# A change to a kernel

A Trainium2 kernel in Tile for eight cores. Each change is traced through the code before it is run; then its result is given, and at the end why.

## The inputs

From the reference program:

~~~python
D_MODEL = 2048
BATCH = 1
SEQ = 256
DEPTH = 2
Q_BLOCK = 128
HALF_WIDTH = D_MODEL // 2
HEAD_DIM_SB = 128
N_HEADS_SB = HALF_WIDTH // HEAD_DIM_SB
N_HEADS_DSA = 16
HEAD_DIM_DSA = HALF_WIDTH // N_HEADS_DSA
N_HEADS_IDX = 8
HEAD_DIM_IDX = 64
TOPK_MAX = 256
N_HEADS_DIL = 16
HEAD_DIM_DIL = D_MODEL // N_HEADS_DIL
DILATED_CONFIGS = ((128, 1), (512, 4), (2048, 16))
N_BUCKETS = 32
BUCKET_MAX_DIST = 2048
N_BIAS_HEADS = 16
D_FF = 4 * D_MODEL
N_EVEN = (DEPTH + 1) // 2
N_ODD = DEPTH // 2
DN_ALPHA = (2 * DEPTH) ** 0.25
DN_BETA = (8 * DEPTH) ** -0.25
LN_EPS = 1e-5
NEG = -1e30
EVEN_WIDTHS = (HALF_WIDTH, HALF_WIDTH, HALF_WIDTH,
               HALF_WIDTH, HALF_WIDTH, HALF_WIDTH,
               N_HEADS_IDX * HEAD_DIM_IDX, HEAD_DIM_IDX,
               N_HEADS_IDX)
EVEN_IN = sum(EVEN_WIDTHS)
ODD_IN = 3 * N_HEADS_DIL * HEAD_DIM_DIL
kernel_name = 'hybrid_stickbreak_dsa_dilated_deepnorm'
_drawn_inputs = setup_float32
def setup_float32(seed: int = 0) -> dict:
    key = jax.random.key(0)
    ks = jax.random.split(key, 12)
    f32 = jnp.float32
    even_scale = np.concatenate([
        np.ones(2 * HALF_WIDTH), np.full(HALF_WIDTH, DN_BETA),
        np.ones(2 * HALF_WIDTH), np.full(HALF_WIDTH, DN_BETA),
        np.ones(N_HEADS_IDX * HEAD_DIM_IDX + HEAD_DIM_IDX + N_HEADS_IDX)]).astype(np.float32)
    odd_scale = np.concatenate([np.ones(2 * D_MODEL), np.full(D_MODEL, DN_BETA)]).astype(np.float32)
    x = jax.random.normal(ks[0], (BATCH, SEQ, D_MODEL), f32)
    even_w_in = jax.random.normal(ks[1], (N_EVEN, D_MODEL, EVEN_IN), f32) * (D_MODEL ** -0.5) * jnp.asarray(even_scale)
    even_w_out = jax.random.normal(ks[2], (N_EVEN, 2 * HALF_WIDTH, D_MODEL), f32) * ((2 * HALF_WIDTH) ** -0.5 * DN_BETA)
    odd_w_in = jax.random.normal(ks[3], (N_ODD, D_MODEL, ODD_IN), f32) * (D_MODEL ** -0.5) * jnp.asarray(odd_scale)
    odd_w_out = jax.random.normal(ks[4], (N_ODD, D_MODEL, D_MODEL), f32) * (D_MODEL ** -0.5 * DN_BETA)
    rel_bias = jax.random.normal(ks[5], (N_BUCKETS, N_BIAS_HEADS), f32) * 0.5
    ln_mix_g = 1.0 + 0.05 * jax.random.normal(ks[6], (DEPTH, D_MODEL), f32)
    ln_mix_b = 0.02 * jax.random.normal(ks[7], (DEPTH, D_MODEL), f32)
    ffn_w1 = jax.random.normal(ks[8], (DEPTH, D_MODEL, D_FF), f32) * (D_MODEL ** -0.5 * DN_BETA)
    ffn_w2 = jax.random.normal(ks[9], (DEPTH, D_FF, D_MODEL), f32) * (D_FF ** -0.5 * DN_BETA)
    ln_ffn_g = 1.0 + 0.05 * jax.random.normal(ks[10], (DEPTH, D_MODEL), f32)
    ln_ffn_b = 0.02 * jax.random.normal(ks[11], (DEPTH, D_MODEL), f32)
    return {'x': x, 'even_w_in': even_w_in, 'even_w_out': even_w_out,
            'odd_w_in': odd_w_in, 'odd_w_out': odd_w_out, 'rel_bias': rel_bias,
            'ln_mix_g': ln_mix_g, 'ln_mix_b': ln_mix_b, 'ffn_w1': ffn_w1, 'ffn_w2': ffn_w2,
            'ln_ffn_g': ln_ffn_g, 'ln_ffn_b': ln_ffn_b}
def setup_float32(seed=0):
    import zlib
    import numpy as np
    out = dict(_drawn_inputs(seed))
    spreads = {}
    factors = {'rel_bias': 2.79}
    for name, (base, spread) in spreads.items():
        noise = np.random.default_rng([zlib.crc32(name.encode()), seed]).standard_normal(out[name].shape)
        drawn = base * np.exp(spread * noise) if base else spread * noise
        out[name] = __import__('jax').numpy.asarray(drawn.astype(out[name].dtype))
    for name, factor in factors.items():
        out[name] = (out[name] * factor).astype(out[name].dtype)
    return out
def setup_inputs():
    return {k: jnp.asarray(v).astype(jnp.bfloat16) for k, v in setup_float32(0).items()}
~~~

## The kernel

This version passes the check below.

~~~python
import math
import ml_dtypes
import numpy as np
import concourse.bass as bass
from concourse import mybir
BF = mybir.dt.bfloat16
F32 = mybir.dt.float32
ALU = mybir.AluOpType
ACT = mybir.ActivationFunctionType
AX = mybir.AxisListType
GROUPS = [list(range(8))]
ALL8 = ("core_a", "core_b", "hbm")
NEG = -1e30
TAKEN = -3e38
ALPHA = 4.0 ** 0.25
EPS = 1e-5
def input_shard_spec():
    return {
        "ffn_w1": (None, None, ALL8),
        "ffn_w2": (None, ALL8, None),
        "odd_w_out": (None, ALL8, None),
    }
def _bucket(dist):
    d_f = np.maximum(dist, 1).astype(np.float32)
    large = 16 + (np.log(d_f / np.float32(16)) / np.float32(math.log(2048 / 16)) * np.float32(16)).astype(np.int32)
    large = np.minimum(large, 31)
    return np.where(dist < 16, dist, large)
def _constants():
    i = np.arange(128)
    s, t = i[:, None], i[None, :]
    c = np.arange(256)[None, :]
    b = np.zeros((128, 1056), np.float32)
    b[:, 0:128] = np.eye(128)
    b[:, 128:256] = np.eye(128)[::-1]
    b[:, 256:272] = (s % 16) == np.arange(16)[None, :]
    b[:, 272:400] = np.where(s >= t, NEG, 0.0)
    b[:, 400:528] = np.where(s >= t, -1.0, 0.0)
    b[:, 528:784] = np.where(c > 128 + s, NEG, 0.0)
    b[:, 784:912] = np.where(s // 8 == t // 8, 1.0 / 2048, 0.0)
    b[:, 912:1056] = np.arange(144)[None, :] == 8 * (s % 16) + 7
    m = np.arange(384)
    d = 255 - m
    onehot = (_bucket(np.maximum(d, 0))[None, :] == np.arange(32)[:, None]).astype(np.float32)
    count = (d <= 128).astype(np.float64) + (d % 4 == 0) + (d % 16 == 0)
    lncount = np.where((d >= 0) & (count > 0), np.log(np.maximum(count, 1)), NEG)
    rows = np.zeros((2, 768), np.float32)
    rows[:, 0:384] = np.where(d >= 0, 0.0, NEG)
    rows[:, 384:768] = lncount
    return b.astype(ml_dtypes.bfloat16), onehot.astype(ml_dtypes.bfloat16), rows
def kernel(tc, ins, outs):
    nc = tc.nc
    out = outs[0]
    V, S, T, G, D = nc.vector, nc.scalar, nc.tensor, nc.gpsimd, nc.sync
    cb, coh, crows = _constants()
    cb_d = nc.inline_tensor(cb, name="cb")
    coh_d = nc.inline_tensor(coh, name="coh")
    crows_d = nc.inline_tensor(crows, name="crows")
    rvec_d = nc.dram_tensor("rvec", [3, 2, 384], BF)
    pid = D.partition_id()
    vpid = V.partition_id()
    S.preload_act_table_set("natural_log_exp_and_others")
    import contextlib
    with contextlib.ExitStack() as es:
        const = es.enter_context(tc.sbuf_pool(name="const", bufs=1))
        wp = es.enter_context(tc.sbuf_pool(name="wp", bufs=1))
        act = es.enter_context(tc.sbuf_pool(name="act", bufs=1))
        pmm = es.enter_context(tc.psum_pool(name="pmm", bufs=3))
        pat = es.enter_context(tc.psum_pool(name="pat", bufs=3))
        psm = es.enter_context(tc.psum_pool(name="psm", bufs=2))
        wdmas = []
        last_pe, after = [None], [None]
        SYNC = mybir.DependencyInfo(mybir.DependencyClass.Sync, mybir.DependencyReason.DATA)
        def wload(dst, src, depth=3):
            i = D.dma_start(out=dst, in_=src)
            if len(wdmas) >= depth:
                tc.add_manual_dep(i.ins, wdmas[-depth].ins.name, SYNC, reason="keep the DMA queues short")
            for gate in (last_pe[0], after[0]):
                if gate is not None:
                    tc.add_manual_dep(i.ins, gate.ins.name, SYNC, reason="load between exchanges")
            wdmas.append(i)
            return i
        def MM(*args, **kw):
            last_pe[0] = T.matmul(*args, **kw)
        def T_(shape, dt, name, bufs=None, tag=None):
            return act.tile(shape, dt, name=name, tag=tag or name, bufs=bufs)
        cbt = const.tile([128, 272], BF, name="cbt")
        S.dma_start(out=cbt[:], in_=cb_d[:, 0:272])
        ident, anti, sel = cbt[:, 0:128], cbt[:, 128:256], cbt[:, 256:272]
        xin = wp.tile([128, 2, 2048], BF, name="xin", tag="big", bufs=10)
        for h in range(2):
            for q in range(2):
                D.dma_start(out=xin[:, h, q * 1024:(q + 1) * 1024],
                            in_=ins["x"][0, h * 128:(h + 1) * 128, q * 1024:(q + 1) * 1024])
        win = ins["even_w_in"][0]
        wI = wp.tile([128, 16, 136], BF, name="wI")
        wD = wp.tile([128, 16, 384], BF, name="wD", tag="wq", bufs=2)
        wB = wp.tile([128, 16, 384], BF, name="wB", tag="wq", bufs=2)
        def cols(src, start, n, k0, k1):
            return src[k0 * 128:k1 * 128, bass.ds(start, n)].rearrange("(a p) f -> p a f", p=128)
        wload(wI[:, :, 0:64], cols(win, 6144 + pid * 64, 64, 0, 16))
        wload(wI[:, :, 64:136], win[:, 6656:6728].rearrange("(a p) f -> p a f", p=128))
        oht = const.tile([32, 384], BF, name="oht")
        S.dma_start(out=oht[:], in_=coh_d[:, :])
        rowst = const.tile([2, 768], F32, name="rowst")
        S.dma_start(out=rowst[:], in_=crows_d[:, :])
        relt = const.tile([32, 2], BF, name="relt")
        D.dma_start(out=relt[:], in_=ins["rel_bias"][:, bass.ds(pid * 2, 2)])
        cct = const.tile([128, 784], BF, name="cct")
        D.dma_start(out=cct[:], in_=cb_d[:, 272:1056])
        negm, causal = cct[:, 0:128], cct[:, 256:512]
        gbt = const.tile([128, 128], BF, name="gbt")
        for j, n in enumerate(("ln_mix_g", "ln_mix_b", "ln_ffn_g", "ln_ffn_b")):
            G.dma_start(out=gbt[j * 32:(j + 1) * 32, :], in_=ins[n][:, :].rearrange("l (k p) -> (l k) p", p=128))
        ones = const.tile([128, 128], F32, name="ones")
        negO = const.tile([128, 128], F32, name="negO")
        negL = const.tile([128, 128], F32, name="negL")
        same = const.tile([128, 128], F32, name="same")
        alphaI = const.tile([128, 128], F32, name="alphaI")
        G.tensor_copy(same[:], cct[:, 512:640])
        G.tensor_scalar(out=alphaI[:], in0=ident, scalar1=ALPHA, scalar2=None, op0=ALU.mult)
        place = cct[:, 640:784]
        gbrow = const.tile([128, 2, 256], BF, name="gbrow")
        G.memset(ones[:], 1.0 / 2048)
        G.memset(negO[:], -1.0)
        G.tensor_copy(negL[:], cct[:, 128:256])
        ones, negO, negL = ones[:], negO[:], negL[:]
        for base, w in ((0, wB), (3072, wD)):
            for j in range(3):
                for q in range(2):
                    wload(w[:, q * 8:q * 8 + 8, j * 128:(j + 1) * 128],
                          cols(win, base + 1024 * j + pid * 128, 128, q * 8, q * 8 + 8))
        wout0 = ins["even_w_out"][0]
        wO0 = wp.tile([128, 2, 2048], BF, name="wO0")
        wload(wO0[:, 0, :], wout0[bass.ds(pid * 128, 128), :])
        wload(wO0[:, 1, :], wout0[bass.ds(pid * 128 + 1024, 128), :])
        W = {}
        pending = []
        def queue_ffn(l):
            w1, w2 = ins["ffn_w1"][l], ins["ffn_w2"][l]
            for q in range(4):
                for e in range(2):
                    def emit(q=q, e=e):
                        if e == 0:
                            W[f"w1{l}", q] = wp.tile([128, 16, 256], BF, name=f"w1_{l}_{q}", tag="big", bufs=10)
                        wload(W[f"w1{l}", q][:, e * 8:e * 8 + 8, :],
                              w1[e * 1024:e * 1024 + 1024, q * 256:q * 256 + 256].rearrange("(a p) f -> p a f", p=128), 2)
                    pending.append((f"w1{l}", emit))
            for q in range(4):
                for e in range(2):
                    def emit(q=q, e=e):
                        if e == 0:
                            W[f"w2{l}", q] = wp.tile([128, 8, 512], BF, name=f"w2_{l}_{q}", tag="big", bufs=10)
                        wload(W[f"w2{l}", q][:, e * 4:e * 4 + 4, :],
                              w2[e * 512:e * 512 + 512, q * 512:q * 512 + 512].rearrange("(a p) f -> p a f", p=128), 2)
                    pending.append((f"w2{l}", emit))
        queue_ffn(0)
        win1 = ins["odd_w_in"][0]
        for q in range(2):
            for j in range(3):
                def emit(q=q, j=j):
                    if j == 0:
                        W["in1", q] = wp.tile([128, 8, 768], BF, name=f"wI1{q}", tag="wq", bufs=2)
                    wload(W["in1", q][:, :, j * 256:(j + 1) * 256], cols(win1, j * 2048 + pid * 256, 256, q * 8, q * 8 + 8), 2)
                pending.append(("in1", emit))
        for e in range(2):
            def emit(e=e):
                if e == 0:
                    W["out1"] = wp.tile([128, 2, 2048], BF, name="wO1")
                wload(W["out1"][:, e, :], ins["odd_w_out"][0][e * 128:(e + 1) * 128, :], 2)
            pending.append(("out1", emit))
        queue_ffn(1)
        hold = set()
        dma_clock = [30000]
        def emit_weight(n=1):
            for _ in range(n):
                if pending and (n == 1 or not hold):
                    pending.pop(0)[1]()
        def need(key):
            while any(k == key for k, _ in pending):
                emit_weight()
        def pump(clock):
            while pending and not hold and dma_clock[0] <= clock + 1700:
                emit_weight()
                dma_clock[0] = max(dma_clock[0], clock) + 1650
        eps = const.tile([128, 1], F32, name="eps")
        V.memset(eps[:], EPS)
        gb = const.tile([128, 128], F32, name="gb")
        hank = const.tile([128, 2, 3, 256], BF, name="hank")
        def ln_gb(which, l):
            o = (0 if which == "mix" else 64) + l * 16
            return gb[:, o:o + 16], gb[:, o + 32:o + 48]
        def tables():
            gbp = psm.tile([128, 128], BF, name="gbp", tag="sm")
            T.transpose(gbp[:], gbt[:], ident)
            S.activation(gb[:], gbp[:], ACT.Copy)
            rp = psm.tile([2, 384], F32, name="rp", tag="sm")
            MM(rp[:], relt[:], oht[:], start=True, stop=True)
            rf = T_([2, 384], F32, "rf", tag="hrelu", bufs=2)
            rv = T_([2, 3, 384], BF, "rv", tag="hrelu", bufs=2)
            V.tensor_tensor(out=rv[:, 0, :], in0=rp[:], in1=rowst[:, 0:384], op=ALU.add)
            V.tensor_tensor(out=rf[:], in0=rp[:], in1=rowst[:, 384:768], op=ALU.add)
            V.tensor_copy(rv[:, 1, :], rf[:])
            V.tensor_tensor(out=rv[:, 2, :], in0=rf[:], in1=rv[:, 1, :], op=ALU.subtract)
            G.dma_start(out=rvec_d[:, :, :].rearrange("c h m -> h c m"), in_=rv[:])
            hankel(0)
        def hankel(c):
            for j in range(2):
                row = rvec_d[c, j:j + 1, 0:256]
                i = (D if c else G).dma_start(out=hank[:, j, c, :], in_=bass.AP(row.tensor, row.offset, [[1, 128], [1, 256]]))
                if c:
                    tc.add_manual_dep(i.ins, last_pe[0].ins.name, SYNC, reason="after the first attention")
        idle = const.tile([128, 512], BF, name="idle")
        V.memset(idle[:], 0.0)
        def warm(n):
            ps = psm.tile([128, 512], F32, name="warm", tag="sm")
            for _ in range(n):
                T.matmul(ps[:], idle[:, 0:128], idle[:], start=True, stop=True)
        xT = [None, None]
        xres = [None, None]
        def fm(ps, xs, w):
            for k in range(16):
                MM(ps, w(k), xs(k), start=(k == 0), stop=(k == 15))
        def tm(ps, xs, w):
            for k in range(16):
                MM(ps, xs(k), w(k), start=(k == 0), stop=(k == 15))
        def mm_tile(shape):
            return pmm.tile(shape, F32, name="mm", tag="mm")
        def gather(dst, src, pattern, h):
            with tc.collective(replica_groups=GROUPS, shared_outs=[dst], sems=1, stream=f"s{h}") as cc:
                (r,) = cc.sems
                n = cc.remote_dma_broadcast_einops(dst, src, remote_sem=r, repeat=pattern)
                cc.wait_inc(r, n, acquire=[dst])
        PASS = 66
        QUARTERS = [(0, 512), (512, 512), (1024, 512), (1536, 512)]
        def scatter(h, tile_of, hold_at, pieces=QUARTERS, evac="act"):
            recv, parts = [], []
            for n, (c, w) in enumerate(pieces):
                if n == hold_at:
                    hold.add(h)
                recv.append(T_([128, w], BF, f"recv{h}{n}", tag=f"recv{h}{c // 512}{c % 512}"))
                part = T_([128, w], BF, f"part{h}", bufs=4) if w == 512 else T_([128, w], BF, f"tail{h}", tag="m_tail", bufs=2)
                ps = yield from tile_of(n, c, w)
                if evac == "dve":
                    last = V.tensor_copy(part[:], ps[:])
                else:
                    last = S.activation(part[:], ps[:], ACT.Copy)
                parts.append(part)
            with tc.collective(replica_groups=GROUPS, shared_outs=[r[:] for r in recv], sems=len(pieces), stream=f"s{h}") as cc:
                for q, r in enumerate(recv):
                    n = cc.remote_dma_broadcast_einops(r[:], parts[q][:], remote_sem=cc.sems[q], rearrange="R (S a) f -> S (R a) f")
                    cc.wait_inc(cc.sems[q], n, acquire=[r[:]])
            return recv, last
        def exchange_ln(h, which, l, tile_of, hold_at):
            recv, last = yield from scatter(h, tile_of, hold_at)
            if (which, l, h) == ("mix", 0, 1):
                warm(10)
            hold.discard(h)
            after[0] = last
            emit_weight(3 if (which, l, h) == ("mix", 0, 0) else 4)
            hold.add(h)
            yield 0, (3000 if which == "ffn" else 3900 if (l, h) != (0, 1) else 4400), 0
            ps = psm.tile([128, 16, 16], F32, name="lnps", tag="sm")
            for k in range(16):
                MM(ps[:, k, :], recv[k // 4][:, (k % 4) * 128:(k % 4 + 1) * 128], sel, start=True, stop=True)
            xp = T_([128, 16, 16], F32, f"xp{h}")
            st = T_([128, 32], F32, f"st{h}")
            sq = T_([128, 16, 16], F32, "sq", bufs=1)
            with tc.high_priority():
                V.scalar_tensor_tensor(out=xp[:], in0=xres[h][:], scalar=ALPHA, in1=ps[:].rearrange("p k a -> p a k"), op0=ALU.mult, op1=ALU.add)
                V.tensor_reduce(out=st[:, 0:16], in_=xp[:], axis=AX.X, op=ALU.add)
                S.activation(sq[:], xp[:], ACT.Square)
                V.tensor_reduce(out=st[:, 16:32], in_=sq[:], axis=AX.X, op=ALU.add)
            yield 400, 1900, 0
            sp = psm.tile([128, 32], F32, name="stps", tag="sm")
            MM(sp[:], ones, st[:], start=True, stop=True)
            mv = T_([128, 48], F32, f"mv{h}")
            g, b = ln_gb(which, l)
            xb = T_([128, 16, 16], BF, f"xb{h}")
            with tc.high_priority():
                S.activation(mv[:, 32:48], sp[:, 0:16], ACT.Square)
                V.tensor_copy(mv[:, 0:16], sp[:, 0:16])
                V.tensor_tensor(out=mv[:, 16:32], in0=sp[:, 16:32], in1=mv[:, 32:48], op=ALU.subtract)
                S.activation(mv[:, 32:48], mv[:, 16:32], ACT.Ln, bias=eps[:])
                S.activation(mv[:, 32:48], mv[:, 32:48], ACT.Exp, scale=-0.5)
                V.tensor_tensor(out=xp[:], in0=xp[:], in1=mv[:, 0:16].unsqueeze(2).to_broadcast([128, 16, 16]), op=ALU.subtract)
                V.tensor_tensor(out=xp[:], in0=xp[:], in1=g.unsqueeze(1).to_broadcast([128, 16, 16]), op=ALU.mult)
                V.tensor_tensor(out=xp[:], in0=xp[:], in1=mv[:, 32:48].unsqueeze(2).to_broadcast([128, 16, 16]), op=ALU.mult)
                after[0] = V.tensor_tensor(out=xb[:], in0=xp[:], in1=b.unsqueeze(1).to_broadcast([128, 16, 16]), op=ALU.add)
            done.add(f"ln{h}")
            r = T_([128, 16, 16], F32, f"xres{h}", bufs=2)
            G.tensor_tensor(out=r[:], in0=xp[:], in1=b.unsqueeze(1).to_broadcast([128, 16, 16]), op=ALU.add)
            xres[h] = r
            full = T_([128, 8, 256], BF, f"xfull{h}")
            gather(full[:], xb[:].rearrange("p a k -> p (a k)"), "R p f -> S p R f", h)
            v = full[:].rearrange("p r (a k) -> p (r a) k", k=16)
            xT[h] = lambda k: v[:, :, k]
            hold.discard(h)
            yield 100, 5000, 1
        def finish_ln(h, tile_of):
            rows = xres[h][:].rearrange("p a (g e) -> p e (a g)", e=2)
            pieces = QUARTERS[:3] + [(1536, 256), (1792, 256)]
            recv, _ = yield from scatter(h, tile_of, None, pieces)
            ps = psm.tile([128, 256], F32, name="fin", tag="sm")
            for e in range(2):
                MM(ps[:, e * 128:(e + 1) * 128], rows[:, e, :], alphaI[:], start=(e == 0), stop=False)
            yield 530, 2500, 0
            for g in range(8):
                q = min(g // 2, 3) if g < 7 else 4
                o = g * 256 - pieces[q][0]
                MM(ps[:], place[:, 7 - g:135 - g], recv[q][:, o:o + 256], start=False, stop=(g == 7))
            st = T_([128, 2], F32, f"fst{h}")
            sq = T_([128, 256], F32, "sq", bufs=1)
            with tc.high_priority():
                V.tensor_reduce(out=st[:, 0:1], in_=ps[:], axis=AX.X, op=ALU.add)
                S.activation(sq[:], ps[:], ACT.Square, accum_out=st[:, 1:2])
            yield 1056, 900, 0
            sp = psm.tile([128, 2], F32, name="fstp", tag="sm")
            MM(sp[:], same[:], st[:], start=True, stop=True)
            mv = T_([128, 4], F32, f"fmv{h}")
            t = T_([128, 256], F32, f"xp{h}")
            o = T_([128, 256], BF, f"xb{h}")
            with tc.high_priority():
                V.tensor_copy(mv[:, 0:2], sp[:])
                V.scalar_tensor_tensor(out=mv[:, 2:3], in0=mv[:, 0:1], scalar=mv[:, 0:1], in1=mv[:, 1:2], op0=ALU.mult, op1=ALU.subtract)
                S.activation(mv[:, 3:4], mv[:, 2:3], ACT.Ln, scale=-1.0, bias=eps[:])
                S.activation(mv[:, 3:4], mv[:, 3:4], ACT.Exp, scale=-0.5)
                V.scalar_tensor_tensor(out=t[:], in0=ps[:], scalar=mv[:, 0:1], in1=gbrow[:, 0, :], op0=ALU.subtract, op1=ALU.mult)
                V.scalar_tensor_tensor(out=o[:], in0=t[:], scalar=mv[:, 3:4], in1=gbrow[:, 1, :], op0=ALU.mult, op1=ALU.add)
            full = T_([128, 8, 256], BF, f"xfull{h}")
            dst = out[0, h * 128:(h + 1) * 128, :].rearrange("(r a) (g c) -> (a g) r c", r=8, g=8)
            with tc.collective(replica_groups=GROUPS, shared_outs=[full[0:64], full[64:128]], sems=2, stream=f"s{h}") as cc:
                for q in range(2):
                    p = slice(q * 64, q * 64 + 64)
                    n = cc.remote_dma_broadcast_einops(full[p], o[p, :], remote_sem=cc.sems[q], repeat="R p f -> S p R f")
                    cc.wait_inc(cc.sems[q], n, acquire=[full[p]])
            for q in range(2):
                D.dma_start(out=dst[q * 64:q * 64 + 64], in_=full[q * 64:q * 64 + 64])
            yield 100, 0, 0
        def late_tables():
            hankel(1)
            hankel(2)
            for n, name in enumerate(("ln_ffn_g", "ln_ffn_b")):
                row = ins[name][1:2, 0:256]
                i = D.dma_start(out=gbrow[:, n, :], in_=bass.AP(row.tensor, row.offset, [[0, 16], [256, 8], [1, 256]]))
                tc.add_manual_dep(i.ins, last_pe[0].ins.name, SYNC, reason="after the first attention")
        def out_tiles(oTs, w, after_ln=False):
            def tile_of(n, c, width):
                if n == 0 and after_ln:
                    yield from wait_for("ln0")
                for i in range(n, 3 if n == 0 else n + 1):
                    if i not in held:
                        held[i] = mm_tile([128, 512])
                        MM(held[i][:], oTs[0], w[:, 0, i * 512:(i + 1) * 512], start=True, stop=False)
                MM(held[n][:], oTs[1], w[:, 1, c:c + 512], start=False, stop=True)
                yield 530, 0, 0
                return held[n]
            held = {}
            return tile_of
        def ffn(h, l):
            need(f"w1{l}")
            if (h, l) == (0, 0):
                late_tables()
            hT = T_([128, 8, 128], BF, f"hT{h}")
            for g in range(2):
                ps = mm_tile([128, 4, 128])
                for j in range(4):
                    m = g * 4 + j
                    fm(ps[:, j, :], xT[h], lambda k: W[f"w1{l}", m // 2][:, k, (m % 2) * 128:(m % 2 + 1) * 128])
                    if j < 3:
                        yield 16 * PASS, 0, 3
                r = T_([128, 4, 128], F32, "hrelu", bufs=2)
                S.activation(r[:], ps[:], ACT.Relu)
                V.tensor_tensor(out=hT[:, g * 4:g * 4 + 4, :], in0=r[:], in1=r[:], op=ALU.mult)
                yield 16 * PASS, (0 if g == 0 else 1300), 3
            need(f"w2{l}")
            prio = -1 if (h, l) == (1, 0) else 3
            held = {}
            def part_tile(n, c, width, k0):
                if n not in held:
                    held[n] = mm_tile([128, width])
                for k in range(k0, k0 + 4):
                    MM(held[n][:], hT[:, k, :], W[f"w2{l}", c // 512][:, k, c % 512:c % 512 + width], start=(k == 0), stop=(k == 7))
                yield width // 32 * PASS, 0, prio
            def tile_of(n, c, width):
                if n != 1:
                    yield from part_tile(n, c, width, 0)
                if n == 0:
                    yield from part_tile(1, 512, 512, 0)
                yield from part_tile(n, c, width, 4)
                return held[n]
            if l == 0:
                yield from exchange_ln(h, "ffn", 0, tile_of, 2)
            else:
                yield from finish_ln(h, tile_of)
        def softmax(lg, w):
            nm = T_([128, 1], F32, "nm", bufs=4)
            V.tensor_reduce(out=nm[:], in_=lg, axis=AX.X, op=ALU.max, negate=True)
            p = T_([128, 256], BF, "pexp", bufs=3)
            sm = T_([128, 1], F32, "sm", bufs=4)
            S.activation(p[:, :w], lg, ACT.Exp, bias=nm[:], accum_out=sm[:])
            rs = T_([128, 1], F32, "rs", bufs=4)
            V.reciprocal(rs[:], sm[:])
            pn = T_([128, 256], BF, "pn", bufs=4)
            V.tensor_scalar(out=pn[:, :w], in0=p[:, :w], scalar1=rs[:], scalar2=None, op0=ALU.mult)
            return pn
        def ptrans(pn, nb):
            tp = pat.tile([128, 2, 128], BF, name="ptp", tag="at")
            for b in range(nb):
                T.transpose(tp[:, b, :], pn[:, b * 128:(b + 1) * 128], ident)
            pT = T_([128, 2, 128], BF, "pT", bufs=4)
            V.tensor_copy(pT[:, :nb, :], tp[:, :nb, :])
            return pT
        kiT = T_([128, 256], BF, "kiT")
        qiT = [T_([64, 128], BF, f"qiT{h}") for h in range(2)]
        qiG = [T_([128, 8, 128], BF, f"qiG{h}", tag=f"hT{h}") for h in range(2)]
        wiT = T_([128, 2, 8], F32, "wiT")
        qd = [[T_([128, 128], BF, f"qd{h}{j}") for j in range(2)] for h in range(2)]
        kd = T_([128, 256], BF, "kd")
        vd = [T_([128, 2, 128], BF, f"vd{h}") for h in range(2)]
        qs = [T_([128, 128], BF, f"qs{h}") for h in range(2)]
        ks = T_([128, 256], BF, "ks")
        vs = T_([128, 2, 128], BF, "vs")
        for h in range(2):
            G.memset(vd[h][:], 0.0)
            for j in range(2):
                G.memset(qd[h][j][:], 0.0)
        mk = [None, None]
        accs = [None, None]
        oTs = [None, None]
        oTd = [None, None]
        done = set()
        def xprep(h):
            t = T_([128, 16, 128], BF, f"xT0_{h}", tag=f"xfull{h}")
            for g in range(4):
                ps = pat.tile([128, 4, 128], BF, name="xtp", tag="at")
                for j in range(4):
                    k = g * 4 + j
                    T.transpose(ps[:, j, :], xin[:, h, k * 128:(k + 1) * 128], ident)
                if g % 2 == 0:
                    V.tensor_copy(t[:, g * 4:g * 4 + 4, :], ps[:])
                else:
                    S.activation(t[:, g * 4:g * 4 + 4, :], ps[:], ACT.Copy)
            r = T_([128, 16, 16], F32, f"xres{h}", bufs=2)
            V.tensor_copy(r[:], t[:, :, bass.ds(vpid * 16, 16)].rearrange("p k a -> p a k"))
            xT[h] = lambda k: t[:, k, :]
            xres[h] = r
            yield 1712, 0, 0
        def idx_proj(h):
            ps = mm_tile([128, 128])
            fm(ps[:], xT[h], lambda k: wI[:, k, 0:128])
            V.tensor_copy(qiT[h][:], ps[0:64, :])
            S.activation(kiT[64:128, h * 128:(h + 1) * 128], ps[64:128, :], ACT.Copy)
            gather(qiG[h][64:128], qiT[h][:], "R p f -> S p R f", h)
            ps = mm_tile([128, 8])
            tm(ps[:], xT[h], lambda k: wI[:, k, 128:136])
            V.tensor_copy(wiT[:, h, :], ps[:])
            yield 2000, 0, 0
        def score(h):
            w = 128 * (h + 1)
            c0 = 128 * (1 - h)
            acc = T_([128, 256], F32, f"acc{h}", tag=f"xp{h}")
            per = 512 // w
            for g in range(8 // per):
                ps = pat.tile([128, 512], F32, name="sc", tag="at")
                for j in range(per):
                    MM(ps[:, j * w:(j + 1) * w], qiG[h][64:128, g * per + j, :], kiT[64:128, 0:w], start=True, stop=True)
                r = T_([128, 512], F32, "screlu", bufs=2)
                S.activation(r[:], ps[:], ACT.Relu)
                for j in range(per):
                    hd = g * per + j
                    V.scalar_tensor_tensor(out=acc[:, :w], in0=r[:, j * w:(j + 1) * w], scalar=wiT[:, h, hd:hd + 1],
                                           in1=(causal[:, c0:256] if hd == 0 else acc[:, :w]), op0=ALU.mult, op1=ALU.add)
                yield 4 * 107, 500, 0
            accs[h] = acc
            if h == 0:
                topk(0)
        def topk(h):
            w = 128 * (h + 1)
            acc = accs[h]
            for it in range(8):
                m8 = T_([128, 8], F32, "m8", bufs=2)
                V.max(out=m8[:], in_=acc[:, :w])
                V.match_replace(out=acc[:, :w], in_to_replace=m8[:], in_values=acc[:, :w], imm_value=TAKEN)
            m = T_([128, 256], BF, f"mk{h}")
            V.tensor_scalar(out=m[:, :w], in0=acc[:, :w], scalar1=-2e38, scalar2=NEG, op0=ALU.is_gt, op1=ALU.mult)
            mk[h] = m
        def proj3(w, evac_qk, evac_v, name):
            ps = {}
            def part(h, j):
                if j == 0:
                    ps[h] = mm_tile([128, 256])
                if j < 2:
                    fm(ps[h][:, j * 128:(j + 1) * 128], xT[h], lambda k: w[:, k, j * 128:(j + 1) * 128])
                if j == 1:
                    evac_qk(h, ps[h])
                    done.add(f"{name}k{h}")
                if j == 2:
                    pv = mm_tile([128, 128])
                    tm(pv[:], xT[h], lambda k: w[:, k, 256:384])
                    evac_v(h, pv)
                    done.add(f"{name}v{h}")
            return part
        def dsa_evac_qk(h, ps):
            for j in range(2):
                S.activation(qd[h][j][64 * j:64 * j + 64, :], ps[64 * j:64 * j + 64, 0:128], ACT.Copy, scale=0.125)
            S.activation(kd[:, h * 128:(h + 1) * 128], ps[:, 128:256], ACT.Copy)
        def dsa_evac_v(h, ps):
            for j in range(2):
                S.activation(vd[j][:, h, 64 * j:64 * j + 64], ps[:, 64 * j:64 * j + 64], ACT.Copy)
        def sb_evac_qk(h, ps):
            S.activation(qs[h][:], ps[:, 0:128], ACT.Copy, scale=128 ** -0.5)
            S.activation(ks[:, h * 128:(h + 1) * 128], ps[:, 128:256], ACT.Copy)
        def sb_evac_v(h, ps):
            S.activation(vs[:, h, :], ps[:], ACT.Copy)
        dsa_part = proj3(wD, dsa_evac_qk, dsa_evac_v, "dsa")
        sb_part = proj3(wB, sb_evac_qk, sb_evac_v, "sb")
        def dsa_attn(h):
            w = 128 * (h + 1)
            c0 = 128 * (1 - h)
            pns = []
            for j in range(2):
                ps = pat.tile([128, 256], F32, name="lg", tag="at")
                MM(ps[:, :w], qd[h][j][:], kd[:, :w], start=True, stop=False)
                MM(ps[:, :w], anti, hank[:, j, 0, c0:256], start=False, stop=False)
                MM(ps[:, :w], ident, mk[h][:, :w], start=False, stop=True)
                pns.append(softmax(ps[:, :w], w))
            yield 6 * 107, 2000, 0
            hold.add(h)
            pTs = []
            for j in range(2):
                pTs.append(ptrans(pns[j], h + 1))
            yield 200, (0 if h == 0 else 600), 0
            yield from wait_for(f"dsav{h}", "dsav0")
            po = pat.tile([128, 128], F32, name="po", tag="at")
            n = 0
            for j in range(2):
                for b in range(h + 1):
                    MM(po[:], vd[j][:, b, :], pTs[j][:, b, :], start=(n == 0), stop=(n == 2 * h + 1))
                    n += 1
            oT = T_([128, 128], BF, f"oTd{h}")
            S.activation(oT[:], po[:], ACT.Copy)
            oTd[h] = oT
            yield 200, 500, 0
            done.add(f"da{h}")
        def sb_attn(h):
            nb = h + 1
            ps = pat.tile([128, 2, 128], F32, name="sbz", tag="at")
            for b in range(nb):
                MM(ps[:, b, :], ks[:, b * 128:(b + 1) * 128], qs[h][:], start=True, stop=(b != h))
                if b == h:
                    MM(ps[:, b, :], ident, negm, start=False, stop=True)
            u = T_([128, 2, 128], F32, "sbu", bufs=2)
            sp = T_([128, 2, 128], F32, "sbsp", bufs=2)
            S.activation(u[:, :nb, :], ps[:, :nb, :], ACT.Abs)
            S.activation(u[:, :nb, :], u[:, :nb, :], ACT.Exp, scale=-1.0)
            S.activation(u[:, :nb, :], u[:, :nb, :], ACT.Ln, bias=1.0)
            V.scalar_tensor_tensor(out=sp[:, :nb, :], in0=ps[:, :nb, :], scalar=0.0, in1=u[:, :nb, :], op0=ALU.max, op1=ALU.add)
            yield 107 * nb, 2300, 0
            p2 = pat.tile([128, 2, 128], F32, name="sbl", tag="at")
            for b in range(nb):
                MM(p2[:, b, :], ks[:, b * 128:(b + 1) * 128], qs[h][:], start=True, stop=False)
                if b == h:
                    MM(p2[:, b, :], ident, negm, start=False, stop=False)
                else:
                    MM(p2[:, b, :], negO, sp[:, 1, :], start=False, stop=False)
                MM(p2[:, b, :], negL, sp[:, b, :], start=False, stop=True)
            a = T_([128, 2, 128], BF, "sba", bufs=2)
            S.activation(a[:, :nb, :], p2[:, :nb, :], ACT.Exp)
            yield 500 * nb, 600, 0
            yield from wait_for(f"sbv{h}", "sbv0")
            po = pat.tile([128, 128], F32, name="po", tag="at")
            for b in range(nb):
                MM(po[:], vs[:, b, :], a[:, b, :], start=(b == 0), stop=(b == nb - 1))
            oT = T_([128, 128], BF, f"oTs{h}")
            V.tensor_copy(oT[:], po[:])
            oTs[h] = oT
            yield 107 * nb, 500, 0
            done.add(f"sa{h}")
        k1 = T_([128, 2, 256], BF, "k1")
        v1 = T_([128, 2, 256], BF, "v1")
        def layer1_mix(h):
            w = 128 * (h + 1)
            c0 = 128 * (1 - h)
            need("out1")
            wI1 = [W["in1", q] for q in range(2)]
            q1 = T_([128, 2, 128], BF, f"q1_{h}")
            pns = []
            def proj(ps, c):
                fm(ps, xT[h], lambda k: wI1[k // 8][:, k % 8, c:c + 128])
            def logits(j):
                ps = pat.tile([128, 256], F32, name="lg", tag="at")
                MM(ps[:, :w], q1[:, j, :], k1[:, j, :w], start=True, stop=False)
                MM(ps[:, :w], anti, hank[:, j, 1, c0:256], start=False, stop=False)
                MM(ps[:, :w], anti, hank[:, j, 2, c0:256], start=False, stop=True)
                pns.append(softmax(ps[:, :w], w))
            for j in range(2):
                ps = mm_tile([128, 2, 128])
                proj(ps[:, 0, :], j * 128)
                yield 1056, 0, 1
                if j == 1:
                    logits(0)
                proj(ps[:, 1, :], 256 + j * 128)
                V.tensor_scalar(out=q1[:, j, :], in0=ps[:, 0, :], scalar1=128 ** -0.5, scalar2=None, op0=ALU.mult)
                S.activation(k1[:, j, h * 128:(h + 1) * 128], ps[:, 1, :], ACT.Copy)
                yield 1056 + j * 200, 0, 1
            hold.add(h)
            ps = mm_tile([128, 256])
            for k in range(16):
                MM(ps[:], xT[h](k), wI1[k // 8][:, k % 8, 512:768], start=(k == 0), stop=(k == 15))
                if k == 4:
                    logits(1)
                if k in (4, 9):
                    yield 700, 0, 1
            S.activation(v1[:, h, :], ps[:], ACT.Copy)
            done.add(f"v1{h}")
            yield 700, 500, 0
            pTs = []
            for j in range(2):
                pTs.append(ptrans(pns[j], h + 1))
            yield 200, 600, 0
            oT1 = []
            hold.add(h)
            for j in range(2):
                po = pat.tile([128, 128], F32, name="po", tag="at")
                for b in range(h + 1):
                    MM(po[:], v1[:, b, j * 128:(j + 1) * 128], pTs[j][:, b, :], start=(b == 0), stop=(b == h))
                oT = T_([128, 128], BF, f"oT1{h}{j}")
                S.activation(oT[:], po[:], ACT.Copy)
                oT1.append(oT[:])
                yield 66 * (h + 1), (0 if j == 0 else 500), 0
            yield from exchange_ln(h, "mix", 1, out_tiles(oT1, W["out1"]), 0)
        now = [0]
        def until(t):
            yield 0, max(0, t - now[0]), 0
        def wait_for(*names):
            while not all(n in done for n in names):
                yield None
        def projections(h):
            arrive = 9300
            for part in (sb_part, dsa_part):
                for j in range(3):
                    arrive += 3000
                    if (h, j) == (0, 0) and part is sb_part:
                        continue
                    yield from until(arrive)
                    part(h, j)
                    yield 1056, 0, 0
        def score_thread(h):
            yield from until(15500)
            yield from score(h)
        def sb_thread(h):
            yield from wait_for(f"sbk{h}", "sbk0")
            yield 0, 700, 0
            yield from sb_attn(h)
        def dsa_thread(h):
            yield from wait_for(f"dsak{h}", "dsak0")
            if h == 1:
                yield from wait_for("da0")
                topk(1)
                yield from until(33500)
            yield 0, 700, 0
            yield from dsa_attn(h)
        def main_thread(h):
            yield from wait_for(f"da{h}", f"sa{h}")
            hold.add(h)
            if h == 0:
                emit_weight()
            yield from exchange_ln(h, "mix", 0, out_tiles((oTs[h][:], oTd[h][:]), wO0, h == 1), 0)
            yield from ffn(h, 0)
            if h == 1:
                yield from wait_for("v10")
            yield from layer1_mix(h)
            yield from ffn(h, 1)
        def run(gens, clock=0):
            live = [[0, 0, n, g] for n, g in enumerate(gens)]
            while live:
                now[0] = clock
                ready = [t for t in live if t[0] <= clock]
                moved = False
                for t in sorted(ready, key=lambda t: (t[1], t[2])):
                    try:
                        got = next(t[3])
                    except StopIteration:
                        live.remove(t)
                        moved = True
                        break
                    if got is None:
                        continue
                    dur, delay, t[1] = got
                    clock += dur
                    t[0] = clock + delay
                    moved = True
                    break
                if not moved:
                    later = [t[0] for t in live if t[0] > clock]
                    assert later, "no thread can go on"
                    clock = min(later)
                pump(clock)
            return clock
        def flat(gen):
            for _ in gen:
                pass
        with tc.manual_schedule(engines={mybir.EngineType.PE}):
            warm(6)
            flat(xprep(0))
            flat(xprep(1))
            warm(9)
            flat(idx_proj(0))
            flat(idx_proj(1))
            tables()
            sb_part(0, 0)
            flat(score(0))
            run([score_thread(1), dsa_thread(0), sb_thread(0), main_thread(0), projections(0),
                 sb_thread(1), dsa_thread(1), main_thread(1), projections(1)], 14200)
~~~

## The check

Each version is built for the chip and then run in the instruction-level simulator with its race detector on. The run must end, and the outputs must be finite and agree with the reference within bounds. A version can fail by a data race, a semaphore race, a deadlock, NaN or inf, wrong values, a read of memory that it has not written, or a refusal by the build. The simulator fills memory that was never written with NaN and refuses most reads of bytes that still belong to an earlier tile. Tile gives a tile its slot at its first write; tiles of one tag take their slots in the order in which the code first writes them, while other ready work may be reordered; a deadlock over slots is found when the kernel is built.

## Change 1, to the kernel above

~~~diff
--- before.py
+++ after.py
@@ -143,16 +143,16 @@
                         if e == 0:
                             W[f"w1{l}", q] = wp.tile([128, 16, 256], BF, name=f"w1_{l}_{q}", tag="big", bufs=10)
                         wload(W[f"w1{l}", q][:, e * 8:e * 8 + 8, :],
-                              w1[e * 1024:e * 1024 + 1024, q * 256:q * 256 + 256].rearrange("(a p) f -> p a f", p=128), 2)
-                    pending.append((f"w1{l}", emit))
+                              w1[e * 1024:e * 1024 + 1024, q * 256:q * 256 + 256].rearrange("(a p) f -> p a f", p=128))
+                    pending.append((f"w1{l}", q, emit))
             for q in range(4):
                 for e in range(2):
                     def emit(q=q, e=e):
                         if e == 0:
                             W[f"w2{l}", q] = wp.tile([128, 8, 512], BF, name=f"w2_{l}_{q}", tag="big", bufs=10)
                         wload(W[f"w2{l}", q][:, e * 4:e * 4 + 4, :],
-                              w2[e * 512:e * 512 + 512, q * 512:q * 512 + 512].rearrange("(a p) f -> p a f", p=128), 2)
-                    pending.append((f"w2{l}", emit))
+                              w2[e * 512:e * 512 + 512, q * 512:q * 512 + 512].rearrange("(a p) f -> p a f", p=128))
+                    pending.append((f"w2{l}", q, emit))
         queue_ffn(0)
         win1 = ins["odd_w_in"][0]
         for q in range(2):
@@ -160,28 +160,41 @@
                 def emit(q=q, j=j):
                     if j == 0:
                         W["in1", q] = wp.tile([128, 8, 768], BF, name=f"wI1{q}", tag="wq", bufs=2)
-                    wload(W["in1", q][:, :, j * 256:(j + 1) * 256], cols(win1, j * 2048 + pid * 256, 256, q * 8, q * 8 + 8), 2)
-                pending.append(("in1", emit))
+                    wload(W["in1", q][:, :, j * 256:(j + 1) * 256], cols(win1, j * 2048 + pid * 256, 256, q * 8, q * 8 + 8))
+                pending.append(("in1", q, emit))
         for e in range(2):
             def emit(e=e):
                 if e == 0:
                     W["out1"] = wp.tile([128, 2, 2048], BF, name="wO1")
-                wload(W["out1"][:, e, :], ins["odd_w_out"][0][e * 128:(e + 1) * 128, :], 2)
-            pending.append(("out1", emit))
+                wload(W["out1"][:, e, :], ins["odd_w_out"][0][e * 128:(e + 1) * 128, :])
+            pending.append(("out1", e, emit))
         queue_ffn(1)
         hold = set()
         dma_clock = [30000]
+        now = [0]
+        arrival = {}
+        def emit_one():
+            key, q, emit = pending.pop(0)
+            emit()
+            dma_clock[0] = max(dma_clock[0], now[0]) + 1590
+            arrival[key, q] = dma_clock[0] + 1500
         def emit_weight(n=1):
             for _ in range(n):
                 if pending and (n == 1 or not hold):
-                    pending.pop(0)[1]()
+                    emit_one()
         def need(key):
-            while any(k == key for k, _ in pending):
-                emit_weight()
-        def pump(clock):
-            while pending and not hold and dma_clock[0] <= clock + 1700:
-                emit_weight()
-                dma_clock[0] = max(dma_clock[0], clock) + 1650
+            while any(k == key for k, _, _ in pending):
+                emit_one()
+        def pump():
+            while pending and not hold and dma_clock[0] <= now[0] + 1700:
+                emit_one()
+        def until(t, prio=0):
+            if t > now[0]:
+                yield 0, t - now[0], prio
+        def loaded(key, q, prio):
+            while (key, q) not in arrival or any((k, p) == (key, q) for k, p, _ in pending):
+                yield None
+            yield from until(arrival[key, q], prio)
         eps = const.tile([128, 1], F32, name="eps")
         V.memset(eps[:], EPS)
         gb = const.tile([128, 128], F32, name="gb")
@@ -255,6 +268,7 @@
             if (which, l, h) == ("mix", 0, 1):
                 warm(10)
             hold.discard(h)
+            dma_clock[0] = max(dma_clock[0], now[0]) + 1460
             after[0] = last
             emit_weight(3 if (which, l, h) == ("mix", 0, 0) else 4)
             hold.add(h)
@@ -295,6 +309,7 @@
             v = full[:].rearrange("p r (a k) -> p (r a) k", k=16)
             xT[h] = lambda k: v[:, :, k]
             hold.discard(h)
+            dma_clock[0] = max(dma_clock[0], now[0] + 3000) + 1460
             yield 100, 5000, 1
         def finish_ln(h, tile_of):
             rows = xres[h][:].rearrange("p a (g e) -> p e (a g)", e=2)
@@ -343,11 +358,11 @@
                 row = ins[name][1:2, 0:256]
                 i = D.dma_start(out=gbrow[:, n, :], in_=bass.AP(row.tensor, row.offset, [[0, 16], [256, 8], [1, 256]]))
                 tc.add_manual_dep(i.ins, last_pe[0].ins.name, SYNC, reason="after the first attention")
-        def out_tiles(oTs, w, after_ln=False):
+        def out_tiles(oTs, w, ahead=False, after_ln=False):
             def tile_of(n, c, width):
                 if n == 0 and after_ln:
                     yield from wait_for("ln0")
-                for i in range(n, 3 if n == 0 else n + 1):
+                for i in range(n, 3 if ahead and n == 0 else n + 1):
                     if i not in held:
                         held[i] = mm_tile([128, 512])
                         MM(held[i][:], oTs[0], w[:, 0, i * 512:(i + 1) * 512], start=True, stop=False)
@@ -357,7 +372,6 @@
             held = {}
             return tile_of
         def ffn(h, l):
-            need(f"w1{l}")
             if (h, l) == (0, 0):
                 late_tables()
             hT = T_([128, 8, 128], BF, f"hT{h}")
@@ -365,6 +379,8 @@
                 ps = mm_tile([128, 4, 128])
                 for j in range(4):
                     m = g * 4 + j
+                    if m % 2 == 0:
+                        yield from loaded(f"w1{l}", m // 2, 3)
                     fm(ps[:, j, :], xT[h], lambda k: W[f"w1{l}", m // 2][:, k, (m % 2) * 128:(m % 2 + 1) * 128])
                     if j < 3:
                         yield 16 * PASS, 0, 3
@@ -372,10 +388,10 @@
                 S.activation(r[:], ps[:], ACT.Relu)
                 V.tensor_tensor(out=hT[:, g * 4:g * 4 + 4, :], in0=r[:], in1=r[:], op=ALU.mult)
                 yield 16 * PASS, (0 if g == 0 else 1300), 3
-            need(f"w2{l}")
             prio = -1 if (h, l) == (1, 0) else 3
             held = {}
             def part_tile(n, c, width, k0):
+                yield from loaded(f"w2{l}", c // 512, prio)
                 if n not in held:
                     held[n] = mm_tile([128, width])
                 for k in range(k0, k0 + 4):
@@ -629,9 +645,6 @@
                 oT1.append(oT[:])
                 yield 66 * (h + 1), (0 if j == 0 else 500), 0
             yield from exchange_ln(h, "mix", 1, out_tiles(oT1, W["out1"]), 0)
-        now = [0]
-        def until(t):
-            yield 0, max(0, t - now[0]), 0
         def wait_for(*names):
             while not all(n in done for n in names):
                 yield None
@@ -665,7 +678,7 @@
             hold.add(h)
             if h == 0:
                 emit_weight()
-            yield from exchange_ln(h, "mix", 0, out_tiles((oTs[h][:], oTd[h][:]), wO0, h == 1), 0)
+            yield from exchange_ln(h, "mix", 0, out_tiles((oTs[h][:], oTd[h][:]), wO0, h == 0, h == 1), 0)
             yield from ffn(h, 0)
             if h == 1:
                 yield from wait_for("v10")
@@ -693,9 +706,13 @@
                     break
                 if not moved:
                     later = [t[0] for t in live if t[0] > clock]
-                    assert later, "no thread can go on"
-                    clock = min(later)
-                pump(clock)
+                    if later:
+                        clock = min(later)
+                    else:
+                        assert pending, "no thread can go on"
+                        emit_one()
+                now[0] = clock
+                pump()
             return clock
         def flat(gen):
             for _ in gen:
~~~

### Trace

1. The diff, in order.
 - `queue_ffn`, `in1`, `out1`: `wload` depth goes from 2 to its default 3. `pending` entries become triples `(key, q, emit)`. Tags `big` (10 slots), `wq` (2) and `wO1`.
 - `emit_one`, `arrival`, `now`, `until` and `loaded` are added or moved up; `need` and `pump` are reworked.
 - `exchange_ln`: two `dma_clock` adjustments.
 - `out_tiles`: new `ahead` flag, affecting tag `mm` (3 PSUM slots).
 - `ffn`: `need` gives way to `loaded` per quarter.
 - `run`: when nothing can move, it calls `emit_one()`; `now[0]` is set before `pump()`.

2. Do names and tuple shapes agree? All four `pending.append` calls now give three fields. `emit_one` unpacks three, `need` uses `k, _, _`, and `loaded` uses `k, p, _`. `now = [0]` moves above its users. `until(15500)`, `until(arrive)` and `until(33500)` fit `until(t, prio=0)`. An `until` that yields nothing is still a generator, so `yield from` is legal. The calls `out_tiles(oT1, W["out1"])` and `out_tiles(..., wO0, h == 0, h == 1)` match the new order of flags. This closes.

3. Can a matmul read a weight not yet written in trace order? Each quarter has two halves, and `arrival[key, q]` is already set after the first. `loaded` also tests `any((k, p) == (key, q) ...)`, so it goes on only when both halves have left `pending`. For w1, `m // 2` over m = 0..7 gives quarters 0..3, tested at each even m; odd m reuses the same quarter. For w2, `c // 512` over 0, 512, 1024, 1536, 1792 gives 0, 1, 2, 3, 3. `layer1_mix` keeps `need("out1")`, and `in1` comes before `out1` in the list, so both are emitted there. The numbers in `arrival` are only estimates; the real wait is Tile's dependency on the tile. Every read follows its write.

4. Can the Python generators stick? A thread waiting on a held-back load yields `None`. If no thread has a future time, `run` calls `emit_one()` without testing `hold`, so `pending` shrinks until the quarter appears. The assertion remains only for an empty list. `wait_for` names are set by threads that themselves progress. This closes.

5. Can slots of `big` form a cycle? First writes run xin, w1_0 (4), w2_0 (4), w1_1, w2_1. w1_1 quarter 0 takes the tenth slot, and quarter 1 takes xin's. Quarter 2 needs w1_0 quarter 0, freed by `ffn(1, 0)`. A cycle needs `ffn(0, 1)` to read w1_1 quarter 2 before `ffn(1, 0)` reads w1_0 on PE. By the model clock (step 7) `ffn(1, 0)` ends near 80k and `ffn(0, 1)` starts near 109k. The `wload` gates `last_pe[0]`, `after[0]` and `wdmas[-depth]` all point backward in the trace. For `wq`, wB and wD have their last readers in the projections, before `in1` is emitted. No cycle.

6. Depth 3 in place of 2 only lets one more load be in flight. The destinations are separate tile regions and Tile orders readers on each DMA's completion. The Trainium skill (DMA: Bandwidth & Descriptors) warns that two DMAs on one engine are not ordered; no load here reads another's output, so the warning does not bite.

7. The serious question is PSUM: PE order is manual and `mm` has 3 slots. Could four `mm` tiles be open at once? In `ffn`, the w2 phase opens tile 0 and tile 1, hence two per thread, and `ffn(1, 0)` has priority -1. If thread 1 enters w2 while thread 0 has both open, a fourth first write would wait for tiles that only later PE work closes. The clock must be followed.
 - Thread 0 starts `ffn(0, 0)` near 43k. One w1_0 half is emitted near 29.5k, three at 31.6k and four at 40.5k, with `dma_clock` reaching about 50.3k; quarters 2 and 3 arrive near 48.6k and 51.8k.
 - The second LN adjustment gives about 52.3k, so w2_0 arrives near 57k, 60.1k, 63.3k and 66.5k.
 - Thread 0 opens tile 0 near 57k and tile 1 at 60.1k to 61.2k, closing both by 63.3k.
 - Thread 1 enters `ffn(1, 0)` near 53k. It needs eight groups of 1056 and fits about five before 60.1k; at equal priority 3 thread 0 is served first. Thread 1 therefore has one open tile during the window: total 3.
 - Later `ffn(1, 0)` holds two near 72k to 80k while thread 0 is in its exchange, or has one open in `layer1_mix`: at most 3.

8. Other `mm` holders. With `ahead` false, `tile_of` opens and closes one tile before its yield, which is less than the former three. `ahead` is true only for h = 0 in mix 0, near 29.5k, when `projections(1)` has closed its q/k tile (j = 1 near 24.3k) and its j = 2 tile closes within one step. In layer 1 both w2 phases have priority 3, and thread 0 wins ties. A thread waits in `loaded` for quarter 1 with only tile 0 open, since the call precedes `mm_tile`; with two open it goes on to quarters 0 and 1, already loaded. So 1 + 2 is the most there.

9. `psm` has 2 slots, and `finish_ln` holds `fin` across two yields while `stps`/`fstp` needs another. If `fin` of both threads were open before thread 0's `fstp`, that write would never get a slot. Does waiting for w2_1 bring the threads together? Going on with the clock: w1_1 is emitted in fours in the two mix exchanges of layer 1, near 98k and 106k. The w2_1 halves follow one by one from `pump`, from about 117k, quarter 3 arriving near 132k. Thread 0 finishes its pieces near 135k, and its `fstp` comes near 141k. Thread 1 starts `ffn(1, 1)` near 117k, has about one w1 group left at 135k, then 1300 and 8.4k of w2, so its `fin` is near 147k. The margin is about 6k, so slots suffice.

10. `hold` and `dma_clock` only place loads. `after[0] = last` is still set before `emit_weight`, and collectives, semaphores and `acquire` lists are untouched. No new operand, dtype or shape reaches an engine, and SBUF tiles are the same in number and size.

11. Weighing: the names close, every weight read follows its write, and the `big` slots make no cycle. The riskiest new thing is the shifted PE interleaving against three `mm` and two `sm` slots. The `mm` side is closed by `yield from loaded(f"w2{l}", c // 512, prio)` standing before `mm_tile`, together with the clock of steps 7 and 9. Those clocks are hand estimates, so a slot deadlock is the remaining danger. The forecast is a pass.

Verdict before the run: it passes the check (chance of passing: 80 in 100).

### Result

The version passed the check.

## Why change 1 passed

A near version deadlocked:

~~~text
concourse.bass_interp.DeadlockException: Deadlock detected!
Tile mm_1691 (needed by I-1692, InstMatmult from kernel.py::83) is waiting for a slot of tag 'mm' (without tag= or offset=, a tile's tag is its name) of pool 'pmm' (bufs=3); all of that tag's slots are held by mm_1668, mm_1687, mm_1689.
If the tiles on a line above must be live at the same time, raise bufs= for their tag or give some of them another tag.
Core 0, ins I-1693, InstMatmult from kernel.py::83 deadlocked waiting for instruction I-1692, InstMatmult from kernel.py::83 to start in instruction I-1693
[cut]
~~~

From that version to this one:

~~~diff
--- before.py
+++ after.py
@@ -359,9 +359,9 @@
                 i = D.dma_start(out=gbrow[:, n, :], in_=bass.AP(row.tensor, row.offset, [[0, 16], [256, 8], [1, 256]]))
                 tc.add_manual_dep(i.ins, last_pe[0].ins.name, SYNC, reason="after the first attention")
-        def out_tiles(oTs, w, after_ln=False):
+        def out_tiles(oTs, w, ahead=False, after_ln=False):
             def tile_of(n, c, width):
                 if n == 0 and after_ln:
                     yield from wait_for("ln0")
-                for i in range(n, 3 if n == 0 else n + 1):
+                for i in range(n, 3 if ahead and n == 0 else n + 1):
                     if i not in held:
                         held[i] = mm_tile([128, 512])
@@ -679,5 +679,5 @@
             if h == 0:
                 emit_weight()
-            yield from exchange_ln(h, "mix", 0, out_tiles((oTs[h][:], oTd[h][:]), wO0, h == 1), 0)
+            yield from exchange_ln(h, "mix", 0, out_tiles((oTs[h][:], oTd[h][:]), wO0, h == 0, h == 1), 0)
             yield from ffn(h, 0)
             if h == 1:
~~~

The place where it could most easily break is PSUM tag `mm`, with `bufs=3` in `pmm`, under the manual PE order. `out_tiles` keeps its first tiles open across a yield, while the other main thread may hold an `mm` tile open across its own yields.

The near version used `range(n, 3 if n == 0 else n + 1)` in every `out_tiles`. Its message fits that loop: the numbers of `mm_1687`, `mm_1689` and `mm_1691` leave room for one matmul after each, I-1692 being the one for the third tile. `mm_1668` was already open, likely another thread's unfinished projection or FFN group; the message does not name the owner or which exchange it was. I-1693, likely the `stop=True` matmul on the first held tile, stands behind I-1692, so nothing frees a slot.

Here `3 if ahead and n == 0` opens three tiles only for `h == 0` in mix 0. Elsewhere each call opens one tile and issues its last matmul before `yield 530, 0, 0`; only the evacuation is left, which runs on another engine and so does not stand behind later PE work.

The deciding rule comes from the message and the code: a fourth live tile of a three-slot tag must wait, and ordered PE work behind it cannot run first. Before change 1 the same three-tile loop passed; there `need` placed the loads and the FFN, though it yielded, did not wait for a load between quarters, so that schedule likely never had a fourth tile open.

On a chip. No chip run of this version is shown, and a pass in the simulator leaves that open.

The trace in hindsight. The forecast was right. Step 8 has the deciding point: with `ahead` false, one tile opens and gets its last matmul before the yield.

Step 10 is false where it says "`hold` and `dma_clock` only place loads". `emit_one` sets `arrival[key, q] = dma_clock[0] + 1500`, and `loaded` delays threads by it, so `dma_clock` also shapes the PE order; step 7 itself uses it that way.

Step 11 names the `loaded` line before `mm_tile` as the closing line. That line helps inside the FFN, but the near version has it and still deadlocked; the `ahead` flag is what differs.

Steps 5, 7, 8 and 9 rest on hand-estimated clocks. The pass settles that no slot deadlock occurs for `mm`, `sm` or `big` in this build, not the estimated times.

To carry over. When a change shifts the interleaving of manually ordered PE threads, count the PSUM tiles each thread leaves open across a yield against the tag's `bufs`, above all where one step opens several tiles ahead.
